# A change to a kernel

A Trainium2 kernel in raw Bass. Each change is traced through the code before it is run; then its result is given, and at the end why.

## The inputs

From the reference program:

~~~python
D_MODEL = 1024
BATCH = 1
SEQ = 1024
DEPTH = 2
RET_HEADS = 4
RET_DK = 128
RET_DV = 256
RET_CHUNK = 128
RET_QK_W = RET_HEADS * RET_DK
RET_V_W = RET_HEADS * RET_DV
DN_HEADS = 8
DN_DK = 128
DN_DV = 128
DN_CHUNK = 64
DN_QK_W = DN_HEADS * DN_DK
DN_V_W = DN_HEADS * DN_DV
CONV_K = 4
CONV_W = 2 * DN_QK_W + DN_V_W
ROPE_BASE = 10000.0
EPS = 1e-6
SPLITS = (RET_QK_W, RET_QK_W, RET_V_W, RET_V_W,
          DN_QK_W, DN_QK_W, DN_V_W, DN_V_W, DN_HEADS, DN_HEADS,
          D_MODEL, D_MODEL)
IN_W = sum(SPLITS)
kernel_name = "hybrid_retention_gated_deltanet_parallel"
_drawn_inputs = setup_inputs
def setup_inputs(seed: int = 0) -> dict:
    key = jax.random.key(seed)
    ks = jax.random.split(key, 12)
    f32 = jnp.float32
    x = jax.random.normal(ks[0], (BATCH, SEQ, D_MODEL), f32)
    norm_gain = 1.0 + 0.02 * jax.random.normal(ks[1], (DEPTH, D_MODEL), f32)
    w_in = jax.random.normal(ks[2], (DEPTH, D_MODEL, IN_W), f32) * D_MODEL ** -0.5
    conv_w = jax.random.normal(ks[3], (DEPTH, CONV_K, CONV_W), f32) * CONV_K ** -0.5
    a_log = jnp.log(jax.random.uniform(ks[4], (DEPTH, DN_HEADS), f32, 1.0, 16.0))
    dt = jnp.exp(jax.random.uniform(ks[5], (DEPTH, DN_HEADS), f32, np.log(1e-3), np.log(1e-1)))
    dt_bias = dt + jnp.log(-jnp.expm1(-dt))
    dn_norm_gain = 1.0 + 0.02 * jax.random.normal(ks[6], (DEPTH, DN_DV), f32)
    w_up_ret = jax.random.normal(ks[7], (DEPTH, RET_V_W, D_MODEL), f32) * RET_V_W ** -0.5
    w_up_dn = jax.random.normal(ks[8], (DEPTH, DN_V_W, D_MODEL), f32) * DN_V_W ** -0.5
    w_out = jax.random.normal(ks[9], (DEPTH, D_MODEL, D_MODEL), f32) * D_MODEL ** -0.5
    final_gain = 1.0 + 0.02 * jax.random.normal(ks[10], (D_MODEL,), f32)
    return {"x": x, "norm_gain": norm_gain, "w_in": w_in, "conv_w": conv_w, "a_log": a_log,
            "dt_bias": dt_bias, "dn_norm_gain": dn_norm_gain, "w_up_ret": w_up_ret,
            "w_up_dn": w_up_dn, "w_out": w_out, "final_gain": final_gain}
def setup_inputs(seed=0):
    import zlib
    import numpy as np
    out = dict(_drawn_inputs(seed))
    spreads = {}
    factors = {'dn_norm_gain': 6.295, 'final_gain': 2.92}
    for name, (base, spread) in spreads.items():
        noise = np.random.default_rng([zlib.crc32(name.encode()), seed]).standard_normal(out[name].shape)
        drawn = base * np.exp(spread * noise) if base else spread * noise
        out[name] = __import__('jax').numpy.asarray(drawn.astype(out[name].dtype))
    for name, factor in factors.items():
        out[name] = (out[name] * factor).astype(out[name].dtype)
    return out
~~~

## The kernel

This version passes the check below. Parts that the changes do not touch are left out, as marked.

~~~python
from contextlib import ExitStack
import numpy as np
import concourse.bass as bass
from concourse import mybir
F32 = mybir.dt.float32
F32R = mybir.dt.float32r
ALU = mybir.AluOpType
ACT = mybir.ActivationFunctionType
P = 128
D_MODEL, SEQ, DEPTH = 1024, 1024, 2
KT = D_MODEL // P
HALF = 512
NHALF = SEQ // HALF
CPH = HALF // P
NCH = SEQ // P
RH, RDV = 4, 256
DH = 8
DK = 128
TAPS = 4
EPS = 1e-6
IN_W = 9232
RQ0, RK0, RV0, RZ0 = 0, 512, 1024, 2048
DQ0, DK0, DV0, DZ0 = 3072, 4096, 5120, 6144
BA0, GR0, GD0 = 7168, 7184, 8208
BASE = 16
NB = P // BASE
LEVELS = [16, 32, 64]
NLV = len(LEVELS)
LVW = P // 2
HBUF = 4
BLK_BA, BLK_K0, BLK_FIRST, BLK_HEADS = 0, 2, 3, 7
BLK_RET = BLK_HEADS + 6 * (DH - 1) + 1
BLK_UPD = BLK_RET + 6 * RH
BLK_UPR = BLK_UPD + KT
BLK_OUT = BLK_UPR + KT
NBLK = BLK_OUT + KT
C_ID, C_UP, C_NT, C_NL, C_BD, C_ONE, C_LV = 0, P, 2 * P, 3 * P, 4 * P, 5 * P, 6 * P
C_E = C_LV + (NLV - 1) * LVW
C_ALL = C_E + BASE
ROW_CONV, ROW_NG, ROW_DN, ROW_FG = 0, 96, 104, 105
ROWS = 113
ARENA = 29984
O_ALL_AT = 13312
HIGH_AT = O_ALL_AT + KT * SEQ
class Signal:
    def __init__(self, handle, per):
        self.sem, self.per = handle, per
    def after(self, t, k):
        return t * self.per + (self.per + k)
# ... lines 50 to 63 left out
    rope = np.stack([np.concatenate([cos, cos]), np.concatenate([-sin, sin])], 1).astype(np.float32)
# ... lines 65 to 69 left out
        ret[h, :, 2 * P] = np.exp((P - 1 - i) * lg) * DK ** -0.5
        ret[h, :, 2 * P + 1] = np.exp(P * lg)
    return {"masks": masks, "rope": rope.reshape(P, 2 * SEQ), "ret": ret.astype(np.float32)}
UNIT_BLOCKS = {"first": "QVDR", "even": "KZQ", "odd": "VDR", "even_last": ("Z", "rk", "rq"), "odd_last": ("rv0", "rv1")}
def unit_schedule(kind):
    blocks = UNIT_BLOCKS[kind]
    shift = 11 if kind == "first" else 0
    slots = [[] for _ in range(32 if kind == "first" else 24)]
    def at(n, *step):
        slots[n].append(step)
    if kind != "first":
        for c in range(CPH):
            at(3 * c, "ks", c)
# ... lines 83 to 88 left out
        at(17, "store")
    def begin(n, d):
        at(n, "gram", d)
        at(n + 1, "keys", d)
        at(n + 2, "nl", d)
    if kind == "first":
        at(2, "mask", 0)
        at(3, "dec", 0)
        begin(6, 0)
    if kind != "odd_last":
        at(shift, "start")
        at(shift + 1, "kc")
        at(shift + 2, "kt")
        at(shift + 2, "vs")
        for k in range(BASE - 1):
# ... lines 104 to 106 left out
        at(shift + 7, "kq")
        at(shift + 8, "spread")
        for n in range(NLV):
            at(shift + 9 + 3 * n, "turn", n)
            at(shift + 10 + 3 * n, "level_v", n)
            at(shift + 11 + 3 * n, "level_x", n)
        at(shift + 20, "vt")
    if kind == "even":
        at(11, "head_scalars")
    if kind in ("first", "even", "odd"):
        at(shift + 12, "mask", 1)
        at(shift + 14, "dec", 1)
        begin(shift + 18, 1)
    def taps(i):
        return [("conv", i, k) for k in range(TAPS)] + [("tanh", i)]
    waiting = {"first": taps(0) + taps(1), "odd": taps(3), "odd_last": [("rope", 1, 1)]}.get(kind, [])
    out, pieces = [], 0
    def spread(n):
        nonlocal waiting
        silus = []
        while waiting and (n > 0 or waiting[0][0] in ("split", "z_silu")):
            x = waiting.pop(0)
            out.append(x)
            if x[0] == "tanh":
                silus.append(("silu", x[1]))
            elif x[0] not in ("split", "z_silu"):
                n -= 1
        waiting = silus + waiting
    for n, steps in enumerate(slots):
        out.extend(steps)
        ahead = []
        for _ in range(2):
            if pieces == 2 * KT * len(blocks):
                break
            if pieces % (2 * KT) == 0:
                waiting.insert(0, ("split", pieces // (2 * KT)))
            out.append(("fill", 1))
            pieces += 1
            if pieces % KT == 0:
                i = pieces // KT - 1
                what, b = blocks[i // 2], i % 2
                out.append(("evac", i // 2, what, b))
                if what in "KQV":
                    if not (kind == "even" and what == "Q" and b == 1):
                        waiting += taps(2 * "KQV".index(what) + b)
                elif what == "Z":
                    ahead.append(("z_silu", b))
                elif what in ("rk", "rq") and not (kind == "even_last" and what == "rq" and b == 1):
                    waiting.append(("rope", ("rk", "rq").index(what), b))
        slot = n - shift
        spread(0 if 3 <= slot < 8 else 1 if 0 <= slot < 18 and slot not in (12, 15) else 2)
        ready = sum(x[0] == "z_silu" for x in waiting)
        waiting = waiting[:ready] + ahead + waiting[ready:]
    while waiting:
        spread(1)
    return out
def build(nc, x, norm_gain, w_in, conv_w, a_log, dt_bias, dn_gain, w_up_ret, w_up_dn, w_out, final_gain,
          masks, rope, ret, out):
    ctx = ExitStack()
    with ctx:
        def sb(name, shape, dt=F32):
            return ctx.enter_context(nc.sbuf_tensor(name, shape, dt))
        def signal(name, per):
            s = Signal(ctx.enter_context(nc.semaphore(name)), per)
            signals.append(s)
            return s
        def plain(name):
            return ctx.enter_context(nc.semaphore(name))
# ... lines 175 to 181 left out
        cols = sb("cols", [P, P])
# ... lines 183 to 189 left out
        ident, upper, ones = mk[:, C_ID:C_ID + P], mk[:, C_UP:C_UP + P], mk[:, C_ONE:C_ONE + P]
        def lower(ap, i):
            return ap.rearrange("p (g w s) -> p g w s", w=2, s=LEVELS[i])[:, :, 1, :]
        def bcast4(ap):
            return ap.unsqueeze(1).to_broadcast([P, CPH, P])
        place = {"at": 0}
        def plan(at=0):
            place["at"] = at
# ... lines 198 to 212 left out
        raw = ar("raw", [P, 2, SEQ + 4])
        acc = ar("acc", [P, 2, HALF])
# ... lines 215 to 223 left out
        dect, xx, gd = (ar(n, [P, CPH, P]) for n in ("dect", "xx", "gd"))
# ... lines 225 to 227 left out
        kc, kd, vb, aT, qd, xT = ([ar(n, [P, CPH, P]) for _ in range(2)] for n in ("kc", "kd", "vb", "aT", "qd", "xT"))
# ... lines 229 to 287 left out
        dense_ps = ctx.enter_context(nc.psum_tensor("dense_ps", [P, 2, HALF], F32))
        wk = [ctx.enter_context(nc.psum_tensor(f"work{n}", [P, HALF], F32)) for n in range(6)]
        def chunks(bank):
            return wk[bank][:, :].rearrange("p (c t) -> p c t", c=CPH)
        x_dram = nc.dram_tensor("x_scratch", [KT, P, SEQ], F32)
        gate_dram = nc.dram_tensor("gate_scratch", [2, KT, P, SEQ], F32)
        l_dram = nc.dram_tensor("l_scratch", [NB, CPH, BASE, BASE], F32)
        o_dram = nc.dram_tensor("o_scratch", [DH, P, SEQ], F32)
        row_dram = nc.dram_tensor("row_scratch", [DH, SEQ], F32)
# ... lines 297 to 308 left out
        dense_ok = [signal("dense_done0", 1), signal("dense_done1", 1)]
        dense_free = [signal("dense_free0", 1), signal("dense_free1", 1)]
# ... lines 311 to 324 left out
        raw_ok = signal("raw_ready", 6)
        conv_s = signal("conv_steps", 24)
        th_ok, zt_ok = signal("tanh_ready", 6), signal("z_tanh", 2)
        kqv_ok = signal("kqv_ready", 6)
# ... lines 329 to 341 left out
        x_ps, x_ok = signal("x_psum", NLV), signal("x_ready", NLV)
# ... lines 343 to 349 left out
        st_ps, st_ok, o_ps = signal("state_psum", CPH), signal("state_ready", CPH), signal("o_psum", CPH)
# ... lines 351 to 375 left out
        def settled(eng):
            eng.sem_inc(waited, 1)
        block = ctx.enter_context(nc.Block())
        def w_src(t, what, col=0):
            return what[t, :, bass.ds(col, P)].rearrange("(k p) n -> p k n", p=P)
# ... lines 381 to 386 left out
            def load_w(g, src, parts=1):
                eng.wait_ge(w_lo_ok.sem, w_lo_ok.after(g, 0))
                settled(eng)
                for a in range(parts):
                    ks = slice(a * KT // parts, (a + 1) * KT // parts)
                    eng.dma_start(w_raw[:, ks, :], src[:, ks, :]).then_inc(w_in_ok.sem, 16)
# ... lines 393 to 424 left out
                def row_load(h, b):
                    u = eng.snap(l * (2 * DH) + (2 * h + b))
                    eng.wait_ge(m_ok.sem, m_ok.after(u, 0))
                    settled(eng)
                    eng.wait_ge(egc_ok.sem, egc_ok.after(u, 0))
                    settled(eng)
                    eng.dma_start(gcb, row_dram[bass.ds(h, 1), b * HALF:(b + 1) * HALF].to_broadcast([P, HALF]))\
                       .then_inc(row_in.sem, 16)
# ... lines 433 to 512 left out
        def _(eng):
            def turn(bank, blocks):
                for c, src in enumerate(blocks):
                    mm = eng.transpose(wk[bank][:, c * P:(c + 1) * P], src, ident)
                return mm
# ... lines 518 to 537 left out
            def dense(*a, **kw):
                for _ in dense_pieces(*a, **kw):
                    pass
# ... lines 541 to 551 left out
            def norm_sums(t):
                eng.wait_ge(n_add.sem, n_add.after(t, KT))
                for b in range(NHALF):
                    eng.matmul(wk[b][:, :], ones, ssq[:, b * HALF:(b + 1) * HALF], start=True, stop=True)\
                       .then_inc(n_ps.sem, 1)
            with eng.Fori(0, DEPTH) as lay:
# ... lines 558 to 578 left out
                def delta_unit(kind, h):
# ... lines 580 to 589 left out
                    def stream():
                        for j in range(len(UNIT_BLOCKS[kind])):
                            yield from dense_pieces(g + (g0 + j), (g0 + j) % 2, act_hi, act_lo)
                    fills = stream()
                    def ch(j, c):
                        return kqv[:, j, nb * HALF + c * P:nb * HALF + (c + 1) * P]
                    for step in unit_schedule(kind):
                        what = step[0]
                        if what == "fill":
                            next(fills)
                        elif what == "gram":
                            d = step[1]
                            half = (nb + d) % 2
                            eng.wait_ge(kqv_ok.sem, kqv_ok.after(hc if d else hn, 1 + half))
                            eng.wait_ge(x_ok.sem, x_ok.after(tn + d, 0))
                            for c in range(CPH):
                                k_c = kqv[:, 0, half * HALF + c * P:half * HALF + (c + 1) * P]
                                mm = eng.matmul(wk[3][:, c * P:(c + 1) * P], k_c, k_c, start=True, stop=True)
                            mm.then_inc(gram_ps.sem, 1)
                        elif what == "kt":
                            eng.wait_ge(vv_ok.sem, vv_ok.after(tn, 0))
                            turn(4, [ch(0, c) for c in range(CPH)]).then_inc(kt_ps.sem, 1)
                        elif what == "qt":
                            eng.wait_ge(kqv_ok.sem, kqv_ok.after(hn, 3 + nb))
                            if t is not None:
                                eng.wait_ge(ob_ok.sem, ob_ok.after(t, 0))
                            turn(1 + nb, [ch(1, c) for c in range(CPH)]).then_inc(qt_ps.sem, 1)
                        elif what == "kq":
                            eng.wait_ge(kqv_ok.sem, kqv_ok.after(hn, 3 + nb))
                            eng.wait_ge(sq_ok.sem, sq_ok.after(tn, 1))
                            for c in range(CPH):
                                mm = eng.matmul(wk[1 + nb][:, c * P:(c + 1) * P], ch(0, c), ch(1, c), start=True, stop=True)
                            mm.then_inc(kq_ps.sem, 1)
                        elif what == "vt":
                            eng.wait_ge(kqv_ok.sem, kqv_ok.after(hn, 5 + nb))
                            if t is not None:
                                eng.wait_ge(st_ok.sem, st_ok.after(t, CPH))
                            turn(0, [ch(2, c) for c in range(CPH)]).then_inc(vt_ps.sem, 1)
                        elif what == "turn":
                            i = step[1]
                            w = P if i < NLV - 1 else LVW
                            eng.wait_ge(xt_ok.sem, xt_ok.after(tn, i + 1))
                            if i == 0:
                                eng.wait_ge(nl_ok.sem, nl_ok.after(tn, 1))
                            if w < P:
                                settled(eng)
                            for c in range(CPH):
                                mm = eng.transpose(wk[3][0:w, c * w:(c + 1) * w], xT[nb][0:w, c, 0:w], ident[0:w, 0:w])
                            mm.then_inc(x_ps.sem, 1)
                        elif what == "level_v":
                            i = step[1]
                            if i == 0:
                                eng.wait_ge(kd_ok.sem, kd_ok.after(tn, 1))
                            for c in range(CPH):
# ... lines 644 to 651 left out
                        elif what == "level_x":
                            i = step[1]
                            w = P if i < NLV - 1 else LVW
                            eng.wait_ge(x_ok.sem, x_ok.after(tn, i + 1))
                            eng.wait_ge(vv_ok.sem, vv_ok.after(tn, i + 1))
                            if w < P:
# ... lines 658 to 708 left out
                def od_ready(b, k):
                    if b == 0:
                        return od_lo_p.sem, od_lo_p.after(l, k + 1)
                    if k % 2 == 0:
                        return od_lo_p.sem, od_lo_p.after(l, KT + k // 2 + 1)
                    return od_lo_v.sem, od_lo_v.after(l, k // 2 + 1)
# ... lines 715 to 717 left out
                    def z_stream(hf):
                        for j in (4, 5):
                            yield from dense_pieces(m + BLK_RET + j, (BLK_RET + j) % 2, act_hi, act_lo,
                                                    halves=(hf,))
                    for hf in range(NHALF):
                        fills = z_stream(hf)
                        def fill(n):
                            for _ in range(n):
                                next(fills)
                        def ch(ap, c):
                            return ap[:, hf * HALF + c * P:hf * HALF + (c + 1) * P]
# ... lines 729 to 804 left out
        def _(eng):
            def squares(t, k):
                eng.wait_ge(n_add.sem, n_add.after(t, k - 1))
                eng.activation(nsq[:, k % 2, :], o_all[:, k, :], ACT.Square).then_inc(n_sq.sem, 1)
            def norm_root(t):
                for b in range(NHALF):
                    seg = slice(b * HALF, (b + 1) * HALF)
                    eng.wait_ge(n_step.sem, n_step.after(t, b + 1))
                    eng.activation(r0[:, seg], ms[:, seg], ACT.Ln).then_inc(n_act.sem, 1)
                    eng.wait_ge(n_act.sem, n_act.after(t, 2 * b + 1))
                    eng.activation(r1[:, seg], r0[:, seg], ACT.Exp, scale=-0.5).then_inc(n_act.sem, 1)
# ... lines 816 to 818 left out
            with eng.Fori(0, DEPTH) as lay:
# ... lines 820 to 822 left out
                for k in range(KT):
                    eng.wait_ge(n_full.sem, n_full.after(l, k + 1))
                    eng.activation(act_hi[:, k, :], hfull[:, k % HBUF, :], ACT.Copy).then_inc(n_hi.sem, 1)
                for b in range(NHALF):
                    eng.wait_ge(dense_ok[b].sem, dense_ok[b].after(n + BLK_BA, 2))
                    eng.activation(ba[:, b * HALF:(b + 1) * HALF], dense_ps[0:16, b, :], ACT.Copy)\
                       .then_inc(b_row.sem, 1)
# ... lines 830 to 835 left out
                eng.wait_ge(b_act.sem, b_act.after(l, 2))
                eng.activation(sp[:, 2, :], sp[:, 1, :], ACT.Exp, scale=-1.0).then_inc(b_act.sem, 1)
                eng.wait_ge(b_act.sem, b_act.after(l, 3))
                eng.activation(sp[:, 1, :], sp[:, 2, :], ACT.Ln, bias=ones[:, 0:1]).then_inc(b_act.sem, 1)
                eng.activation(sp[:, 3, :].rearrange("p (h c) -> p h c", h=DH),
                               btk[:, :, 0:DH].rearrange("p c h -> p h c"), ACT.Tanh, scale=0.5).then_inc(b_act.sem, 1)
                eng.wait_ge(b_gcps.sem, b_gcps.after(l, 1))
                eng.activation(sp[:, 0, :].rearrange("p (h c) -> p h c", h=DH),
                               wk[4][:, 0:64].rearrange("p (c h) -> p h c", h=DH), ACT.Exp).then_inc(b_act.sem, 1)
                eng.activation(small[:, 1, :, :], wk[4][:, 0:64].rearrange("p (c h) -> p h c", h=DH), ACT.Copy)\
                   .then_inc(b_act.sem, 1)
                eng.wait_ge(b_dve.sem, b_dve.after(l, 8))
                eng.activation(small[:, 3, :, :], sp[:, 2, :].rearrange("p (h c) -> p h c", h=DH), ACT.Exp)\
                   .then_inc(b_act.sem, 1)
                eng.wait_ge(b_act.sem, b_act.after(l, 7))
                eng.activation(small[:, 4, :, :], small[:, 1, :, :], ACT.Copy, scale=-1.0).then_inc(b_act.sem, 1)
                def raw_evac(g, t, i):
                    j, b = i // 2, i % 2
                    eng.wait_ge(dense_ok[b].sem, dense_ok[b].after(g, 1))
                    eng.wait_ge(conv_s.sem, conv_s.after(t, 8 if j == 2 else 0))
                    eng.activation(raw[:, j % 2, 3 + b * HALF:3 + (b + 1) * HALF], dense_ps[:, b, :], ACT.Copy)\
                       .then_inc(raw_ok.sem, 1)
                    eng.wait_ge(raw_ok.sem, raw_ok.after(t, i + 1))
                    eng.sem_inc(dense_free[b].sem, 1)
                def ret_swap(t, g, j, b):
                    eng.wait_ge(dense_ok[b].sem, dense_ok[b].after(g, 1))
                    eng.wait_ge(rrot.sem, rrot.after(t, 4 * j + 2 * b - 2))
                    for s in range(2):
                        eng.activation(swap[64 * s:64 * s + 64, b, :], dense_ps[64 - 64 * s:128 - 64 * s, b, :],
                                       ACT.Copy).then_inc(swap_ok.sem, 1)
                def ret_v(t, g, e, b):
                    eng.wait_ge(dense_ok[b].sem, dense_ok[b].after(g, 1))
                    eng.wait_ge(rtok_ps.sem, rtok_ps.after(t, 0))
                    eng.activation(rvT[:, e, b * HALF:(b + 1) * HALF], dense_ps[:, b, :], ACT.Copy).then_inc(rv_ok.sem, 1)
                    eng.wait_ge(rv_ok.sem, rv_ok.after(t, 2 * e + b + 1))
                    eng.sem_inc(dense_free[b].sem, 1)
                for b in range(NHALF):
                    raw_evac(n + BLK_K0, l * DH, b)
                def delta_unit(kind, h):
                    b = 0 if kind in ("even", "even_last") else 1
                    nb = 1 - b
                    g0 = {"first": BLK_FIRST, "even": BLK_HEADS, "odd": BLK_HEADS + 3, "even_last": BLK_RET - 1,
                          "odd_last": BLK_RET + 2}[kind]
                    g = eng.snap(n + h * 6) if kind in ("even", "odd") else n
# ... lines 880 to 884 left out
                    for step in unit_schedule(kind):
                        what = step[0]
                        if what == "evac":
# ... lines 888 to 891 left out
                            elif of == "Z":
                                eng.wait_ge(dense_ok[half].sem, dense_ok[half].after(gg, 1))
                                eng.wait_ge(sz_ok.sem, sz_ok.after(hn, 0))
                                eng.wait_ge(gt_st[half].sem, gt_st[half].after(hc, 0))
# ... lines 896 to 918 left out
                        elif what == "dec":
# ... lines 920 to 935 left out
                            if t is not None:
                                eng.wait_ge(st_ok.sem, st_ok.after(t, CPH))
                            eng.activation(egl[:, wb, :], egcb[:, :, P - 1], ACT.Copy).then_inc(egl_ok.sem, 1)
                        elif what == "start":
                            eng.wait_ge(xp_ps.sem, xp_ps.after(tn, 0))
                            eng.activation(xs, mk[:, C_E:C_E + BASE].unsqueeze(1).to_broadcast([P, CPH, BASE]), ACT.Copy)\
                               .then_inc(xs_ok.sem, 1)
                        elif what == "kc":
                            eng.wait_ge(kqv_ok.sem, kqv_ok.after(hn, 1 + nb))
                            if t is not None:
                                eng.wait_ge(ks_ps[nb].sem, ks_ps[nb].after(hz, 0 if nb else CPH - 1))
                            eng.activation(kc[nb], kqv[:, 0, nb * HALF:(nb + 1) * HALF].rearrange("p (c t) -> p c t", c=CPH),
                                           ACT.Copy).then_inc(kc_ok.sem, 1)
                        elif what == "qt":
                            eng.wait_ge(qt_ps.sem, qt_ps.after(tn, 1))
                            if t is not None:
                                eng.wait_ge(og_s.sem, og_s.after(t, 0))
                            eng.activation(sq, wk[1 + nb][:, :], ACT.Square).then_inc(sq_ok.sem, 1)
                        elif what == "turn":
                            i = step[1]
                            eng.wait_ge(x_ps.sem, x_ps.after(tn, i + 1))
                            w = P if i < NLV - 1 else LVW
                            eng.wait_ge(xp_ps.sem, xp_ps.after(tn, i))
                            eng.activation(xx[0:w, :, 0:w], wk[3][0:w, 0:CPH * w].rearrange("p (c t) -> p c t", c=CPH),
                                           ACT.Copy).then_inc(x_ok.sem, 1)
                        elif what == "xu":
                            c = step[1]
                            eng.wait_ge(xu_ps.sem, xu_ps.after(t, c + 1))
                            eng.wait_ge(o_ps.sem, o_ps.after(t, c - 1))
                            eng.activation(vn[:, c % 2, :], wk[0][:, P:2 * P], ACT.Copy).then_inc(vn_ok.sem, 1)
                        elif what == "osq":
                            eng.wait_ge(o_ps.sem, o_ps.after(t, CPH))
# ... lines 968 to 984 left out
                def o_d_load(i):
                    b, k = i // KT, i % KT
                    if i >= KT + 4 and k % 2:
                        eng.wait_ge(od_lo_v.sem, od_lo_v.after(l, (k - 4) // 2 + 1))
                    elif i >= KT + 4:
                        eng.wait_ge(od_lo_p.sem, od_lo_p.after(l, KT + (k - 4) // 2 + 1))
                    elif i >= 4:
                        eng.wait_ge(od_lo_p.sem, od_lo_p.after(l, i - 3))
                    eng.dma_start(stage[:, i % 4, :], o_dram[k, :, b * HALF:(b + 1) * HALF]).then_inc(od_in[i % 4].sem, 16)
                def o_d_hi(i):
                    b, k = i // KT, i % KT
                    eng.wait_ge(od_in[i % 4].sem, od_in[i % 4].after(l, 16 * (i // 4 + 1)))
                    eng.wait_ge(dense_ok[b].sem, dense_ok[b].after(n + BLK_UPD - 1, 1))
                    eng.activation(act_hi[:, k, b * HALF:(b + 1) * HALF], stage[:, i % 4, :], ACT.Copy)\
                       .then_inc(od_hi.sem, 1)
                    if i + 4 < 2 * KT:
                        o_d_load(i + 4)
# ... lines 1002 to 1034 left out
                def gate_load(a, j, b):
                    eng.wait_ge(yg_ok.sem, yg_ok.after(l * (2 * KT) + (a * KT + j), b - 1))
                    eng.dma_start(gy[:, b, :], gate_dram[a, j, :, b * HALF:(b + 1) * HALF]).then_inc(g_in[b].sem, 16)
# ... lines 1038 to 1073 left out
        def _(eng):
            def split_w(g, slot, inc=1):
                eng.wait_ge(w_in_ok.sem, w_in_ok.after(g, 16 * inc))
                eng.wait_ge(dense_ok[1].sem, dense_ok[1].after(g, -1))
                eng.tensor_copy(w_hi[:, slot, :, :], w_raw[:, :, :]).then_inc(w_hi_ok.sem, inc)
# ... lines 1079 to 1112 left out
            def norm_lo(t, k):
                eng.wait_ge(n_hi.sem, n_hi.after(t, k + 1))
                eng.tensor_tensor(act_lo[:, k, :], hfull[:, k % HBUF, :], act_hi[:, k, :].bitcast(F32), ALU.subtract)\
                   .then_inc(n_lo[1].sem, 1)
            def add_squares(t, k):
                eng.wait_ge(n_sq.sem, n_sq.after(t, k + 1))
                if k == 0:
                    eng.tensor_copy(ssq, nsq[:, 0, :]).then_inc(n_add.sem, 1)
                else:
                    eng.wait_ge(n_add.sem, n_add.after(t, k))
                    eng.tensor_tensor(ssq, ssq, nsq[:, k % 2, :], ALU.add).then_inc(n_add.sem, 1)
# ... lines 1124 to 1129 left out
            with eng.Fori(0, DEPTH) as lay:
# ... lines 1131 to 1138 left out
                for lo in n_lo:
                    eng.wait_ge(lo.sem, lo.after(l, KT // 2))
                eng.memset(raw[:, :, 0:3], 0.0).then_inc(halo_ok.sem, 1)
                split_w(n + BLK_K0, BLK_K0 % 2)
                eng.wait_ge(b_tokps.sem, b_tokps.after(l, 1))
# ... lines 1144 to 1151 left out
                eng.scalar_tensor_tensor(out=sp[:, 2, :], in0=sp[:, 0, :], scalar=0.0, in1=sp[:, 1, :],
                                         op0=ALU.max, op1=ALU.add).then_inc(b_dve.sem, 1)
                eng.wait_ge(b_dve.sem, b_dve.after(l, 3))
                eng.scalar_tensor_tensor(out=g_tok[:, :, :], in0=sp[:, 2, :].rearrange("p (c h) -> p c h", h=DH),
                                         scalar=-1.0, in1=abias[:, 2, :].unsqueeze(1).to_broadcast([P, NCH, DH]),
                                         op0=ALU.mult, op1=ALU.mult).then_inc(b_dve.sem, 1)
                eng.wait_ge(b_act.sem, b_act.after(l, 5))
                eng.tensor_scalar(small[:, 0, :, :], sp[:, 3, :].rearrange("p (h c) -> p h c", h=DH), 0.5, 0.5,
                                  ALU.mult, ALU.add).then_inc(b_dve.sem, 2)
                eng.wait_ge(b_act.sem, b_act.after(l, 7))
                eng.wait_ge(b_dve.sem, b_dve.after(l, 6))
                eng.tensor_tensor(small[:, 2, :, :], small[:, 0, :, :],
                                  sp[:, 0, :].rearrange("p (h c) -> p h c", h=DH), ALU.mult).then_inc(b_dve.sem, 1)
                eng.tensor_tensor(sp[:, 2, :].rearrange("p (h c) -> p h c", h=DH),
                                  wk[4][:, 64:128].rearrange("p (c h) -> p h c", h=DH), small[:, 1, :, :],
                                  ALU.subtract).then_inc(b_dve.sem, 1)
# ... lines 1168 to 1170 left out
                def head_scalars(t, h):
                    eng.tensor_copy(hs, small[:, :, bass.ds(h, 1), :].rearrange("p a h c -> p a (h c)"))\
                       .then_inc(hs_ok.sem, 1)
                def ret_rope(t, j, b):
                    i = 2 * j + b
                    seg = slice(b * HALF, (b + 1) * HALF)
                    eng.wait_ge(swap_ok.sem, swap_ok.after(t, 2 * i + 2))
                    eng.wait_ge(rpart.sem, rpart.after(t, i))
                    eng.tensor_tensor(rt1, dense_ps[:, b, :], rope_t[:, 0, seg], ALU.mult).then_inc(rrot.sem, 1)
                    eng.tensor_tensor(rt2, swap[:, b, :], rope_t[:, 1, seg], ALU.mult).then_inc(rrot.sem, 1)
                    eng.wait_ge(rrot.sem, rrot.after(t, 2 * i + 2))
                    eng.sem_inc(dense_free[b].sem, 1)
                    eng.wait_ge(ro_ps.sem, ro_ps.after(t, 0))
                    eng.tensor_tensor(rkq[:, j, seg], rt1, rt2, ALU.add).then_inc(rpart.sem, 1)
                def per_token(ap):
                    return ap.unsqueeze(2).to_broadcast([P, CPH, P])
                def delta_unit(kind, h):
# ... lines 1188 to 1192 left out
                    tn = eng.snap(l * (2 * DH) + (2 * h + b + 1))
                    t = eng.snap(l * (2 * DH) + (2 * h + b)) if kind != "first" else None
                    hn = eng.snap(l * DH + (h + b))
                    hz = eng.snap(l * DH + h) if kind != "first" else None
                    hc = eng.snap(l * DH + (h + 1))
                    ns_of = slice(CPH * nb, CPH * nb + CPH)
                    def conv(i, k):
                        src = raw[:, (i // 2) % 2, k + i % 2 * HALF:k + (i % 2 + 1) * HALF]
                        wcol = cols[:, bass.ds(ROW_CONV + 24 * k + 8 * (1, 0, 2)[i // 2] + (h + 1), 1)]
                        if k == 0:
                            eng.wait_ge(raw_ok.sem, raw_ok.after(hc, i + 1))
                            eng.wait_ge(kqv_ok.sem, kqv_ok.after(hc, i - 1))
                            eng.tensor_scalar(acc[:, i % 2, :], src, wcol, None, ALU.mult).then_inc(conv_s.sem, 1)
                        else:
                            eng.wait_ge(conv_s.sem, conv_s.after(hc, 4 * i + k))
                            eng.scalar_tensor_tensor(out=acc[:, i % 2, :], in0=src, scalar=wcol, in1=acc[:, i % 2, :],
                                                     op0=ALU.mult, op1=ALU.add).then_inc(conv_s.sem, 1)
                    def silu(i):
                        old = l * (2 * DH) + (2 * h + i % 2)
                        eng.wait_ge(th_ok.sem, th_ok.after(hc, i + 1))
                        if kind != "first" and i < 4:
                            eng.wait_ge(kq_ps.sem, kq_ps.after(old, 1))
                        if kind != "first" and i < 2:
                            eng.wait_ge(kc_ok.sem, kc_ok.after(old, 1))
                        elif kind != "first" and i < 4:
                            eng.wait_ge(qd_ok.sem, qd_ok.after(old, 1))
                        elif kind != "first":
                            eng.wait_ge(vt_ps.sem, vt_ps.after(old, 1))
                        eng.scalar_tensor_tensor(out=kqv[:, i // 2, i % 2 * HALF:(i % 2 + 1) * HALF], in0=th[:, i % 2, :],
                                                 scalar=1.0, in1=acc[:, i % 2, :], op0=ALU.add, op1=ALU.mult)\
                           .then_inc(kqv_ok.sem, 1)
                    for step in unit_schedule(kind):
                        what = step[0]
                        if what == "split":
                            idx = g0 + step[1] + 1
                            split_w(g + idx, idx % 2)
                        elif what == "conv":
                            conv(step[1], step[2])
                        elif what == "silu":
                            silu(step[1])
                        elif what == "z_silu":
                            half = step[1]
                            eng.wait_ge(zt_ok.sem, zt_ok.after(hn, half + 1))
                            eng.wait_ge(o_st[half].sem, o_st[half].after(hn, 0))
# ... lines 1237 to 1246 left out
                        elif what == "gram":
                            tw = eng.snap(tn + step[1])
                            eng.wait_ge(gram_ps.sem, gram_ps.after(tw, 1))
                            eng.tensor_tensor(gd, chunks(3), bcast4(ident), ALU.mult).then_inc(ky_s.sem, 1)
                            eng.wait_ge(ky_s.sem, ky_s.after(tw, 1))
                            eng.tensor_reduce(ky[:, 0, :], gd, mybir.AxisListType.X, ALU.add).then_inc(ky_s.sem, 1)
# ... lines 1253 to 1390 left out
                    def z_silu(hf, e):
                        eng.wait_ge(rth_ok.sem, rth_ok.after(t, 2 * hf + e + 1))
                        eng.scalar_tensor_tensor(out=rsz[:, e, hf * HALF:(hf + 1) * HALF], in0=rth[:, e, :],
                                                 scalar=1.0, in1=dense_ps[:, hf, :], op0=ALU.add, op1=ALU.mult)\
                           .then_inc(rsz_ok.sem, 1)
                        eng.wait_ge(rsz_ok.sem, rsz_ok.after(t, 2 * hf + e + 1))
                        eng.sem_inc(dense_free[hf].sem, 1)
# ... lines 1398 to 1463 left out
                def gated(a, j, b, dst):
                    g = l * (2 * KT) + (a * KT + j)
                    eng.wait_ge(dense_ok[b].sem, dense_ok[b].after(n + (BLK_UPR if a else BLK_UPD) + j, 1))
                    eng.wait_ge(g_in[b].sem, g_in[b].after(g, 16))
                    eng.scalar_tensor_tensor(out=dst, in0=gy[:, b, :], scalar=1.0, in1=dense_ps[:, b, :],
                                             op0=ALU.add, op1=ALU.mult).then_inc(yg_ok.sem, 1)
                    eng.wait_ge(yg_ok.sem, yg_ok.after(g, b + 1))
                    eng.sem_inc(dense_free[b].sem, 1)
# ... lines 1472 to 1506 left out
        def _(eng):
            def split_w(g, slot, inc=1):
                eng.wait_ge(w_hi_ok.sem, w_hi_ok.after(g, inc))
                eng.tensor_tensor(w_lo[:, slot, :, :], w_raw[:, :, :], w_hi[:, slot, :, :].bitcast(F32), ALU.subtract)\
                   .then_inc(w_lo_ok.sem, inc)
            eng.memset(negh[:, :], -0.5).then_inc(pool_set, 1)
            eng.wait_ge(pool_set, 1)
            with eng.Fori(0, DEPTH) as lay:
# ... lines 1515 to 1517 left out
                for k in range(0, KT, 2):
                    eng.wait_ge(n_hi.sem, n_hi.after(l, k + 1))
                    eng.tensor_tensor(act_lo[:, k, :], hfull[:, k % HBUF, :], act_hi[:, k, :].bitcast(F32),
                                      ALU.subtract).then_inc(n_lo[0].sem, 1)
                split_w(n + BLK_K0, BLK_K0 % 2)
                split_w(n + BLK_FIRST, BLK_FIRST % 2)
                def delta_unit(kind, h):
                    b = 0 if kind in ("even", "even_last") else 1
                    nb = 1 - b
                    g0 = {"first": BLK_FIRST, "even": BLK_HEADS, "odd": BLK_HEADS + 3, "even_last": BLK_RET - 1,
                          "odd_last": BLK_RET + 2}[kind]
                    g = eng.snap(n + h * 6) if kind in ("even", "odd") else n
                    tn = eng.snap(l * (2 * DH) + (2 * h + b + 1))
                    t = eng.snap(l * (2 * DH) + (2 * h + b)) if kind != "first" else None
                    hn = eng.snap(l * DH + (h + b))
                    hz = eng.snap(l * DH + h) if kind != "first" else None
                    gcb3 = gcb.rearrange("p (c t) -> p c t", c=CPH)
                    for step in unit_schedule(kind):
                        what = step[0]
                        if what == "split":
                            idx = g0 + step[1] + 1
                            split_w(g + idx, idx % 2)
                        elif what == "mask":
                            w = tn + step[1]
                            eng.wait_ge(row_in.sem, row_in.after(w, 16))
                            eng.wait_ge(v_ps.sem, v_ps.after(w - 1 if step[1] else w, 0))
                            eng.tensor_tensor(decl[(nb + step[1]) % 2], bcast4(mk[:, C_NL:C_NL + P]), gcb3, ALU.subtract).then_inc(m_ok.sem, 1)
                            eng.wait_ge(aT_ok.sem, aT_ok.after(w, 0))
                            eng.tensor_tensor(dect, gcb3, bcast4(mk[:, C_NT:C_NT + P]), ALU.add).then_inc(m_ok.sem, 1)
                        elif what == "keys":
                            tw = eng.snap(tn + step[1])
                            eng.wait_ge(ky_s.sem, ky_s.after(tw, 6))
                            eng.wait_ge(vs_ok.sem, vs_ok.after(tw, 0))
                            eng.tensor_tensor(ky[:, 4, :], ky[:, 1, :], negh[:, 0:CPH], ALU.pow).then_inc(ky_p.sem, 1)
                        elif what == "qt":
                            eng.wait_ge(kqv_ok.sem, kqv_ok.after(hn, 3 + nb))
                            eng.wait_ge(egc_ok.sem, egc_ok.after(tn, 1))
                            if t is not None:
                                eng.wait_ge(o_ps.sem, o_ps.after(t, 0))
                            eng.tensor_tensor(qd[nb], kqv[:, 1, nb * HALF:(nb + 1) * HALF]
                                              .rearrange("p (c t) -> p c t", c=CPH), egcb, ALU.mult).then_inc(qd_ok.sem, 1)
                        elif what == "og":
                            eng.wait_ge(og_s.sem, og_s.after(t, 2))
                            eng.tensor_tensor(og[:, 2, :], og[:, 1, :], negh[:, 0:CPH], ALU.pow).then_inc(og_p.sem, 1)
# ... lines 1562 to 1603 left out
_INS = ["x", "norm_gain", "w_in", "conv_w", "a_log", "dt_bias", "dn_norm_gain", "w_up_ret", "w_up_dn", "w_out",
        "final_gain"]
def kernel(**inputs):
# ... lines 1607 to 1612 left out
    for name, a in given.items():
        arrays[f"in_{name}"] = a
        args.append(nc.dram_tensor(f"in_{name}", a.shape, mybir.dt.from_np(a.dtype), kind="ExternalInput").ap())
    out = nc.dram_tensor("out_0", [1, SEQ, D_MODEL], F32, kind="ExternalOutput").ap()
# ... lines 1617 to 1620 left out
~~~

## The check

Each version is built for the chip and then run in the instruction-level simulator with its race detector on. The run must end, and the outputs must be finite and agree with the reference within bounds. A version can fail by a data race, a semaphore race, a deadlock, NaN or inf, wrong values, a read of memory that it has not written, or a refusal by the build. The simulator fills memory that was never written with NaN and refuses most reads of bytes that still belong to an earlier tile.

## Change 1, to the kernel above

~~~diff
--- before.py
+++ after.py
@@ -73,7 +73,7 @@
 UNIT_BLOCKS = {"first": "QVDR", "even": "KZQ", "odd": "VDR", "even_last": ("Z", "rk", "rq"), "odd_last": ("rv0", "rv1")}
 def unit_schedule(kind):
     blocks = UNIT_BLOCKS[kind]
-    shift = 11 if kind == "first" else 0
+    shift = 12 if kind == "first" else 0
     slots = [[] for _ in range(32 if kind == "first" else 24)]
     def at(n, *step):
         slots[n].append(step)
@@ -92,9 +92,9 @@
         at(n + 1, "keys", d)
         at(n + 2, "nl", d)
     if kind == "first":
-        at(2, "mask", 0)
-        at(3, "dec", 0)
-        begin(6, 0)
+        at(1, "mask", 0)
+        at(2, "dec", 0)
+        begin(3, 0)
     if kind != "odd_last":
         at(shift, "start")
         at(shift + 1, "kc")
@@ -110,16 +110,16 @@
             at(shift + 9 + 3 * n, "turn", n)
             at(shift + 10 + 3 * n, "level_v", n)
             at(shift + 11 + 3 * n, "level_x", n)
-        at(shift + 20, "vt")
+        at(shift + 19, "vt")
     if kind == "even":
         at(11, "head_scalars")
     if kind in ("first", "even", "odd"):
         at(shift + 12, "mask", 1)
         at(shift + 14, "dec", 1)
-        begin(shift + 18, 1)
+        begin(shift + 16, 1)
     def taps(i):
         return [("conv", i, k) for k in range(TAPS)] + [("tanh", i)]
-    waiting = {"first": taps(0) + taps(1), "odd": taps(3), "odd_last": [("rope", 1, 1)]}.get(kind, [])
+    waiting = {"first": [("tanh", 0)] + taps(1), "odd": taps(3), "odd_last": [("rope", 1, 1)]}.get(kind, [])
     out, pieces = [], 0
     def spread(n):
         nonlocal waiting
@@ -138,7 +138,7 @@
         for _ in range(2):
             if pieces == 2 * KT * len(blocks):
                 break
-            if pieces % (2 * KT) == 0:
+            if pieces % (2 * KT) == 0 and not (kind == "first" and pieces == 0):
                 waiting.insert(0, ("split", pieces // (2 * KT)))
             out.append(("fill", 1))
             pieces += 1
@@ -601,7 +601,7 @@
                             d = step[1]
                             half = (nb + d) % 2
                             eng.wait_ge(kqv_ok.sem, kqv_ok.after(hc if d else hn, 1 + half))
-                            eng.wait_ge(x_ok.sem, x_ok.after(tn + d, 0))
+                            eng.wait_ge(x_ok.sem, x_ok.after(tn, NLV - 1 if d else 0))
                             for c in range(CPH):
                                 k_c = kqv[:, 0, half * HALF + c * P:half * HALF + (c + 1) * P]
                                 mm = eng.matmul(wk[3][:, c * P:(c + 1) * P], k_c, k_c, start=True, stop=True)
@@ -634,7 +634,8 @@
                             if w < P:
                                 settled(eng)
                             for c in range(CPH):
-                                mm = eng.transpose(wk[3][0:w, c * w:(c + 1) * w], xT[nb][0:w, c, 0:w], ident[0:w, 0:w])
+                                dst = wk[3][:, c * P:(c + 1) * P] if w == P else wk[4][0:w, (CPH + c) * w:(CPH + c + 1) * w]
+                                mm = eng.transpose(dst, xT[nb][0:w, c, 0:w], ident[0:w, 0:w])
                             mm.then_inc(x_ps.sem, 1)
                         elif what == "level_v":
                             i = step[1]
@@ -839,6 +840,15 @@
                 eng.activation(sp[:, 1, :], sp[:, 2, :], ACT.Ln, bias=ones[:, 0:1]).then_inc(b_act.sem, 1)
                 eng.activation(sp[:, 3, :].rearrange("p (h c) -> p h c", h=DH),
                                btk[:, :, 0:DH].rearrange("p c h -> p h c"), ACT.Tanh, scale=0.5).then_inc(b_act.sem, 1)
+                def raw_evac(g, t, i):
+                    j, b = i // 2, i % 2
+                    eng.wait_ge(dense_ok[b].sem, dense_ok[b].after(g, 1))
+                    eng.wait_ge(conv_s.sem, conv_s.after(t, 8 if j == 2 else 0))
+                    eng.activation(raw[:, j % 2, 3 + b * HALF:3 + (b + 1) * HALF], dense_ps[:, b, :], ACT.Copy)\
+                       .then_inc(raw_ok.sem, 1)
+                    eng.wait_ge(raw_ok.sem, raw_ok.after(t, i + 1))
+                    eng.sem_inc(dense_free[b].sem, 1)
+                raw_evac(n + BLK_K0, l * DH, 0)
                 eng.wait_ge(b_gcps.sem, b_gcps.after(l, 1))
                 eng.activation(sp[:, 0, :].rearrange("p (h c) -> p h c", h=DH),
                                wk[4][:, 0:64].rearrange("p (c h) -> p h c", h=DH), ACT.Exp).then_inc(b_act.sem, 1)
@@ -849,14 +859,6 @@
                    .then_inc(b_act.sem, 1)
                 eng.wait_ge(b_act.sem, b_act.after(l, 7))
                 eng.activation(small[:, 4, :, :], small[:, 1, :, :], ACT.Copy, scale=-1.0).then_inc(b_act.sem, 1)
-                def raw_evac(g, t, i):
-                    j, b = i // 2, i % 2
-                    eng.wait_ge(dense_ok[b].sem, dense_ok[b].after(g, 1))
-                    eng.wait_ge(conv_s.sem, conv_s.after(t, 8 if j == 2 else 0))
-                    eng.activation(raw[:, j % 2, 3 + b * HALF:3 + (b + 1) * HALF], dense_ps[:, b, :], ACT.Copy)\
-                       .then_inc(raw_ok.sem, 1)
-                    eng.wait_ge(raw_ok.sem, raw_ok.after(t, i + 1))
-                    eng.sem_inc(dense_free[b].sem, 1)
                 def ret_swap(t, g, j, b):
                     eng.wait_ge(dense_ok[b].sem, dense_ok[b].after(g, 1))
                     eng.wait_ge(rrot.sem, rrot.after(t, 4 * j + 2 * b - 2))
@@ -869,8 +871,7 @@
                     eng.activation(rvT[:, e, b * HALF:(b + 1) * HALF], dense_ps[:, b, :], ACT.Copy).then_inc(rv_ok.sem, 1)
                     eng.wait_ge(rv_ok.sem, rv_ok.after(t, 2 * e + b + 1))
                     eng.sem_inc(dense_free[b].sem, 1)
-                for b in range(NHALF):
-                    raw_evac(n + BLK_K0, l * DH, b)
+                raw_evac(n + BLK_K0, l * DH, 1)
                 def delta_unit(kind, h):
                     b = 0 if kind in ("even", "even_last") else 1
                     nb = 1 - b
@@ -956,7 +957,8 @@
                             eng.wait_ge(x_ps.sem, x_ps.after(tn, i + 1))
                             w = P if i < NLV - 1 else LVW
                             eng.wait_ge(xp_ps.sem, xp_ps.after(tn, i))
-                            eng.activation(xx[0:w, :, 0:w], wk[3][0:w, 0:CPH * w].rearrange("p (c t) -> p c t", c=CPH),
+                            src = wk[3][:, :] if w == P else wk[4][0:w, CPH * w:2 * CPH * w]
+                            eng.activation(xx[0:w, :, 0:w], src.rearrange("p (c t) -> p c t", c=CPH),
                                            ACT.Copy).then_inc(x_ok.sem, 1)
                         elif what == "xu":
                             c = step[1]
@@ -1158,6 +1160,20 @@
                 eng.wait_ge(b_act.sem, b_act.after(l, 5))
                 eng.tensor_scalar(small[:, 0, :, :], sp[:, 3, :].rearrange("p (h c) -> p h c", h=DH), 0.5, 0.5,
                                   ALU.mult, ALU.add).then_inc(b_dve.sem, 2)
+                def conv(t, h, i, k):
+                    src = raw[:, (i // 2) % 2, k + i % 2 * HALF:k + (i % 2 + 1) * HALF]
+                    wcol = cols[:, bass.ds(ROW_CONV + 24 * k + 8 * (1, 0, 2)[i // 2] + h, 1)]
+                    if k == 0:
+                        eng.wait_ge(raw_ok.sem, raw_ok.after(t, i + 1))
+                        eng.wait_ge(kqv_ok.sem, kqv_ok.after(t, i - 1))
+                        eng.tensor_scalar(acc[:, i % 2, :], src, wcol, None, ALU.mult).then_inc(conv_s.sem, 1)
+                    else:
+                        eng.wait_ge(conv_s.sem, conv_s.after(t, 4 * i + k))
+                        eng.scalar_tensor_tensor(out=acc[:, i % 2, :], in0=src, scalar=wcol, in1=acc[:, i % 2, :],
+                                                 op0=ALU.mult, op1=ALU.add).then_inc(conv_s.sem, 1)
+                for k in range(TAPS):
+                    conv(l * DH, 0, 0, k)
+                split_w(n + BLK_FIRST + 1, (BLK_FIRST + 1) % 2)
                 eng.wait_ge(b_act.sem, b_act.after(l, 7))
                 eng.wait_ge(b_dve.sem, b_dve.after(l, 6))
                 eng.tensor_tensor(small[:, 2, :, :], small[:, 0, :, :],
@@ -1196,17 +1212,6 @@
                     hz = eng.snap(l * DH + h) if kind != "first" else None
                     hc = eng.snap(l * DH + (h + 1))
                     ns_of = slice(CPH * nb, CPH * nb + CPH)
-                    def conv(i, k):
-                        src = raw[:, (i // 2) % 2, k + i % 2 * HALF:k + (i % 2 + 1) * HALF]
-                        wcol = cols[:, bass.ds(ROW_CONV + 24 * k + 8 * (1, 0, 2)[i // 2] + (h + 1), 1)]
-                        if k == 0:
-                            eng.wait_ge(raw_ok.sem, raw_ok.after(hc, i + 1))
-                            eng.wait_ge(kqv_ok.sem, kqv_ok.after(hc, i - 1))
-                            eng.tensor_scalar(acc[:, i % 2, :], src, wcol, None, ALU.mult).then_inc(conv_s.sem, 1)
-                        else:
-                            eng.wait_ge(conv_s.sem, conv_s.after(hc, 4 * i + k))
-                            eng.scalar_tensor_tensor(out=acc[:, i % 2, :], in0=src, scalar=wcol, in1=acc[:, i % 2, :],
-                                                     op0=ALU.mult, op1=ALU.add).then_inc(conv_s.sem, 1)
                     def silu(i):
                         old = l * (2 * DH) + (2 * h + i % 2)
                         eng.wait_ge(th_ok.sem, th_ok.after(hc, i + 1))
@@ -1227,7 +1232,7 @@
                             idx = g0 + step[1] + 1
                             split_w(g + idx, idx % 2)
                         elif what == "conv":
-                            conv(step[1], step[2])
+                            conv(hc, h + 1, step[1], step[2])
                         elif what == "silu":
                             silu(step[1])
                         elif what == "z_silu":
@@ -1521,6 +1526,7 @@
                                       ALU.subtract).then_inc(n_lo[0].sem, 1)
                 split_w(n + BLK_K0, BLK_K0 % 2)
                 split_w(n + BLK_FIRST, BLK_FIRST % 2)
+                split_w(n + BLK_FIRST + 1, (BLK_FIRST + 1) % 2)
                 def delta_unit(kind, h):
                     b = 0 if kind in ("even", "even_last") else 1
                     nb = 1 - b
~~~

### Trace

1. Hunks in order.
- `shift` for "first" goes from 11 to 12; `slots` stays 32 long.
- "first": mask 0, dec 0 and `begin` move to slots 1, 2, 3.
- "vt" moves to shift+19; `begin(.,1)` to shift+16.
- `waiting` for "first" loses the four conv(0,k) steps; ("split",0) is dropped for "first".
- PE "gram": the `x_ok` wait becomes `after(tn, 2)` for d=1.
- PE "turn" level 2 writes `wk[4][0:64, 256:512]`; ACT "turn" reads it there.
- ACT: `raw_evac(...,0)` moves before the `b_gcps` wait; half 1 stays after.
- DVE: `conv` is hoisted; four taps of piece 0 and `split_w(n+BLK_FIRST+1)` run in the prologue.
- POOL: the matching `split_w` is added to its prologue.

2. Slot bounds. In "first" the highest printed index is "vt" at 12+19 = 31, `begin(28,1)` reaches 30, level_x(2) is at 12+17 = 29. All are below 32. The steps inside the `BASE - 1` loop are left out.

3. Counts. The hoisted conv adds 4 to `conv_s` and the schedule loses 4, so 24 per head holds. `l * DH` equals `hc` with h = -1, which the silu and gram waits of "first" imply; the call of `delta_unit` is left out. The `wcol` row is `ROW_CONV + 24k + 8 + 0`, equal to the old `(h + 1)` at h = -1. The dropped split had idx = 3+0+1 = 4 = `BLK_FIRST + 1`, slot 0; DVE and POOL each regain exactly one.

4. Slot order for shift 0 after the change: 15 turn 2; 16 level_v 2, gram 1; 17 store, level_x 2, keys 1; 18 nl 1; 19 vt. In "first" the same order runs at 27 to 31.

5. Does gram(1) overwrite `wk[3]` under a reader? ACT reads `wk[3]` in turn 0 and turn 1 and increments `x_ok` on each. With NLV = 3, `after(tn, 2)` = 3tn+5 is the second increment of this unit, so turn 1's copy is complete. Turn 2's copy reads `wk[4]` now, another bank. The previous gram's printed reader, `eng.tensor_tensor(gd, chunks(3), ...)`, precedes "nl" on DVE, and turn 0 waits `nl_ok.after(tn, 1)`. For d = 0, `after(tn, 0)` equals the old `after(tn + 0, 0)`. Bank 3 is guarded.

6. Who else uses `wk[4]` when turn 2 writes it? "kt" fills all 512 columns with `turn(4, ...)`; level_v 0 waits `kd_ok.after(tn, 1)` on PE before turn 2 is issued, so that reader has finished if kd is the reader. The next "kt" waits `vv_ok.after(tn, 0)`, and on PE it follows level_x(2), which waits `x_ok.after(tn, 3)`, the completion of ACT's read of `wk[4]`. The Trainium skill, PSUM — Partial Sum Buffer, warns that two engines on one bank and quadrant collide even on disjoint columns. So a level_v 2 write into `wk[4]` at slot 16, beside ACT's read, would be a conflict; the banks of level_v and level_x are in lines left out. The printed lines show no such write. Shapes: columns (4+c)·64 to (5+c)·64, last 448:512; ACT reads 256:512 as [64, 4, 64], matching `xx[0:64, :, 0:64]`. ACT may read PSUM.

7. Does the earlier gram(1) wait on a silu that comes later in the order? It needs `kqv_ok.after(hc, 1 + half)`.
- "even": nb = 1, half = 0, needs silu(0). K half 0 evacuates at slot 3, `spread` is 0 for slots 3 to 7. Taking the queue: slot 8 split 1 and conv(0,0); 9 conv 1; 10 conv 2; 11 conv 3; slot 12 (n = 2) z_silu 0, tanh 0, conv(1,0), with silu(0) put first; slot 13 emits silu(0). That precedes slot 16.
- "odd": nb = 0, half = 1, needs silu(1), emitted in the preceding "even".
- "first": nb = 0, d = 1 needs silu(1), emitted early.
No inversion.

8. "first", gram(0) at slot 3 needs silu(0). Slot value is n-12 < 0, so `spread(2)`. Slot 0: tanh 0, conv(1,0), then silu(0) is queued first. Slot 1: silu 0, conv(1,1). Gram 0 at slot 3 follows. silu(0) waits `th_ok`; tanh 0 on ACT follows `raw_evac(...,1)`, and its taps ran in the DVE prologue. conv(1,0) waits `raw_ok.after(hc, 2)`, met by that evacuation. "qt" and "kq" need Q pieces: Q half 0 evacuates at slot 3, half 1 at 7; taps(2) drain by about slot 6, long before shift+7 = 19.

9. "vt" at shift+19 waits `kqv_ok.after(hn, 5 + nb)`. "odd": nb = 0, needs silu(4). Queue: taps(3) with n = 1 at slots 0, 1, 2 gives conv 0 to 2; slots 3 to 7 none; 8 conv 3; 9 tanh 3; 10 silu 3; 11 conv(4,0); 12 conv 1, 2; 13 conv 3; 14 tanh 4; 15 silu 4. That is before 19. "even": nb = 1, needs silu(5) of head `hn`, emitted in the previous unit. "first": V evacuates at slots 11 and 15, silu(4) falls well before 31. `st_ok.after(t, CPH)` belongs to state steps around slots 0 to 17.

10. Prologue cycle? ACT now waits `dense_ok[0].after(n+2, 1)` before it reaches the `b_gcps` wait. If PE issued the dense of block K0 after an instruction needing later `b_act` counts, a cycle would form. `b_gcps` depends on `g_tok`, written by DVE before the hoisted conv; the PE order is left out. DVE conv waits `raw_ok.after(l*DH, 1)`, given by ACT before its increments 6 and 7; ACT's wait `b_dve.after(l, 8)` comes after that evacuation. The new DVE split waits `w_in_ok` of block n+4 and `dense_ok[1].after(n+4, -1)`, which is the completion of block n+2 half 1 on PE, the last user of slot 0. That matmul needs `dense_free[1]` from block `n + BLK_BA`, not from `raw_evac(...,1)`. The load of n+4 waits `w_lo_ok.after(n+4, 0)`, POOL's split of n+3, which needs DVE's split of n+3 to lie before this point; the printed lines do not show where it lies (1144 to 1151 or 1168 to 1170). If it lay in the later range, DVE would block for ever. This remains the open risk.

11. Halo. conv(0,0) reads `raw[:, 0, 0:512]`, including columns 0:3 from `eng.memset(raw[:, :, 0:3], 0.0).then_inc(halo_ok.sem, 1)` on the same engine. The Trainium skill, VectorE: DVE Perf Modes, says a same-engine read-after-write needs a semaphore or an intervening op. Between them lie split K0 and the wait on `raw_ok`, which depends on the dense using that split. No printed line waits for `halo_ok`. `acc` reuse is covered by `kqv_ok.after(t, -1)`.

12. Moving nl 1 to slot 18 puts it after level_x 2 on the list; keys waits `ky_s` and `vs_ok` unchanged.

13. Weighing. No printed line gives a certain fault. Possible ones rank as a bank conflict on `wk[4]`, then a prologue deadlock over the split order, then an unordered halo read; all rest on unprinted lines. The riskiest new access is ACT's read of `wk[4][0:64, 256:512]`, closed by `x_ps.after(tn, i + 1)` before it and `x_ok.after(tn, i + 1)` in level_x after it. The forecast is a pass.

Verdict before the run: it passes the check (chance of passing: 62 in 100).

### Result

The version failed with a data race.

~~~text
PsumBankConflict: PSUM bank conflict (core 0): Activation READ(work4) and the earlier PE WRITE(work4) both use PSUM bank 6, partitions 0-31, and nothing orders them: the earlier instruction is PE instruction #397 and engine Activation is only synchronized with PE instructions through #387.
Prior Instruction I-1601 :  PE Matmult out=[dt.float32@work4_set+192:[[512, 64], [1, 64]]] in=[dt.float32@arena_set+1937904:[[29984, 64], [1, 64]], dt.float32@arena_set+1931696:[[29984, 64], [1, 64]]] start_tensor_calc=True stop_tensor_calc=True tile_size=(64, 64) tile_position=(64, 0)  update:S[level_v_psum]++1
Current Instruction I-5356 : ACT Activation wait:S[level_x_psum]>=R[Activation_tmp_5314] out=[dt.float32@arena_set+11312:[[29984, 64], [128, 4], [1, 64]]] in=[dt.float32@work4_set+256:[[512, 64], [1, 256]], 0, 1, 0] func=ActivationFunctionType.Copy  update:S[x_ready]++1
~~~

## Trying a fix

Step 6 names this conflict, then dismisses it. `work4_set+192` is, by its 64 by 64 shape and `level_v_psum`, very likely level_v 2's c = 3; `work4_set+256` is ACT's turn 2 read. PE #397 lies past #387. Level_v 2 needs `x_ok` first; that keeps bank 3 free.

~~~diff
--- before.py
+++ after.py
@@ -642,4 +642,7 @@
                             if i == 0:
                                 eng.wait_ge(kd_ok.sem, kd_ok.after(tn, 1))
+                            elif i == NLV - 1:
+                                eng.wait_ge(x_ok.sem, x_ok.after(tn, i + 1))
+                                settled(eng)
                             for c in range(CPH):
                                 dst = slice(c * LVW, (c + 1) * LVW)
~~~

The wait `x_ok.after(tn, 3)` holds level_v 2 until ACT's copy out of `wk[4]` is complete. ACT's turn 2 needs only turn 2 and level_x 1 from PE, both issued earlier, so no cycle arises. `settled` follows the wait as in turn 2. Level_x 1 already waits for `vv_ok` before turn 2 writes the bank. The remaining risk is an unprinted user of bank 4, or a later fault of the earlier gram or "vt". Chance of passing: 80 in 100.

The patched version passed the check.

The pass confirms that ordering level_v 2 after `x_ok` removes the conflict (the patched version was not run on a chip). The try inferred level 2 from a left-out loop; the run bears that out. It is a cure. It gives up the overlap of level_v 2 with ACT's turn 2 copy, and makes level_x 2's `x_ok` wait redundant. That `settled(eng)` is needed is not proven. No other printed place needs mending.

## Why change 1 failed

The rule that decides, from the message and the Trainium skill, PSUM — Partial Sum Buffer: no two engines may use one bank and quadrant at once, even on disjoint columns. In the earlier passing kernel ACT copied from `wk[3]`, a bank apart from level_v 2's output. A chip would be harmed where the two overlap: that page reports `PSUM_COLLISION`, status 1004 and wrong reads (not run on a chip).

The trace in hindsight. Step 6 named the conflict, then closed on "The printed lines show no such write." Step 13 called the read "closed by" `x_ps` and the `x_ok` wait in level_x, assuming that level_v 2, which lies between them, uses another bank.

Printed waits pointed to bank `wk[4]`. "kt" waits `vv_ok.after(tn, 0)` before `turn(4, ...)`, and level_x waits `vv_ok.after(tn, i + 1)`, which suggests that `vv_ok` marks a read of level_v's output in that bank. The offset `(CPH + c) * w` also skips columns 0:256, as if occupied.

Steps 7 to 9 count "tanh" against `n`, but `spread` does not. Slot 12 of "even" and slot 0 of "first" also emit conv(1,1), and silu 4 of "odd" falls at slot 14, not 15. Their conclusions stand. Step 4 carries "store" over to "first" as well, but `at(17, "store")` has no `shift`, so it never lies at slot 29; nothing rests on that.

The prologue and halo lines of steps 10 and 11 also stand in the patched version, which passed.

To carry over. When a change moves a PE output into spare columns of a PSUM bank already in use, list the other accesses to that bank and quadrant by PE, ScalarE or VectorE. Each must be ordered with the moved write, and with its reader, where the two are on different engines, whatever the columns. Here the one to find was a PE step issued between that write and the wait on its reader's completion.
